# A change to a kernel

A Trainium2 kernel in raw Bass. Each change is traced through the code before it is run; then its result is given, and at the end why.

## The inputs

From the reference program:

~~~python
D_MODEL = 1024
BATCH = 1
SEQ = 512
DEPTH = 1
NSA_HEADS = 8
NSA_GROUPS = 2
HEADS_PER_GROUP = NSA_HEADS // NSA_GROUPS
HEAD_DIM = 64
NSA_WIDTH = NSA_HEADS * HEAD_DIM
KV_WIDTH = NSA_GROUPS * HEAD_DIM
CMP_BLOCK = 32
CMP_STRIDE = 16
CMP_HIDDEN = 256
SEL_BLOCK = 64
SEL_TOPK = 16
WINDOW = 512
Q_BLOCK = 64
ROPE_THETA = 10000.0
FORCED_SCORE = 1.0e4
NEG = -1.0e30
S5_WIDTH = D_MODEL // 2
S5_GROUP = 16
S5_GROUPS = S5_WIDTH // S5_GROUP
S5_STATE = 64
DT_MIN = 1.0e-3
DT_MAX = 1.0e-1
N_BRANCHES = 2
RMS_EPS = 1.0e-6
D_IN = NSA_WIDTH + 6 * KV_WIDTH + 3 * NSA_HEADS + NSA_WIDTH + 2 * S5_WIDTH + N_BRANCHES * D_MODEL
kernel_name = "hybrid_nsa_s5_gated_block"
~~~

The reference program's inputs, by name, type and shape:

~~~text
x: float32 [1, 512, 1024]
norm_g: float32 [1, 1024]
w_in: float32 [1, 1024, 4888]
cmp_pos_k: float32 [1, 32, 64]
cmp_pos_v: float32 [1, 32, 64]
cmp_w1_k: float32 [1, 2048, 256]
cmp_w2_k: float32 [1, 256, 64]
cmp_w1_v: float32 [1, 2048, 256]
cmp_w2_v: float32 [1, 256, 64]
s5_lam_re: float32 [1, 32, 64]
s5_lam_im: float32 [1, 32, 64]
s5_log_dt: float32 [1, 32]
s5_b_re: float32 [1, 32, 64, 16]
s5_b_im: float32 [1, 32, 64, 16]
s5_c_re: float32 [1, 32, 16, 64]
s5_c_im: float32 [1, 32, 16, 64]
s5_d: float32 [1, 512]
w_glu: float32 [1, 512, 512]
b_glu: float32 [1, 512]
w_proj_nsa: float32 [1, 512, 1024]
w_proj_s5: float32 [1, 512, 1024]
w_out: float32 [1, 1024, 1024]
final_g: float32 [1024]
~~~

## The kernel

This version passes the check below. Parts that the changes do not touch are left out, as marked.

~~~python
from contextlib import ExitStack
import concourse.bass as bass
from concourse import mybir
F32 = mybir.dt.float32
F32R = mybir.dt.float32r
ALU = mybir.AluOpType
ACT = mybir.ActivationFunctionType
AX_X = mybir.AxisListType.X
P = 128
T, D = 512, 1024
NT = T // P
KT = D // P
HEADS, GROUPS, DH = 8, 2, 64
HPG = HEADS // GROUPS
NC = 32
S5W = 512
SG, SC, SN = 32, 16, 64
CH = 4
NCH = T // CH
RUN, NRUN = 8, NCH // 8
RUN2 = 4
GP = SG // 2
EPS = 1.0e-6
BIG = 1.0e30
TWO_PI = 6.283185307179586
MAGIC = 12582912.0
PI_A, PI_B = 6.28125, 0.0019340515136718750
PI_C = TWO_PI - PI_A - PI_B
COL = dict(q=0, kc=512, vc=640, ksl=768, vsl=896, kwi=1024, vwi=1152, gl=1280, gn=1304, u=1816, gs=2328,
           mga=2840, mgb=3864)
VAL_N = 2 * P + 3 * HEADS
NRAW, NSPLIT = 3, 2
BLK = 1024
def weight_blocks():
    b = [(f"u{t}", 1) for t in range(4)] + [(f"q{t}", 1) for t in range(4)]
    b += [(n, 1) for n in ("ksl", "kwi", "kc", "vc", "val0", "val1", "val2")]
    b += [(f"w1k{i}", 0) for i in range(4)] + [(f"w1v{i}", 0) for i in range(4)]
    b += [(n, 1) for n in ("gs0", "gs1", "gs2", "gs3", "gn0", "gn1", "glu0", "gn2", "glu1", "gn3")]
    for dp in range(4):
        b += [(f"pb{dp}", 1), (f"mgb{2 * dp}", 1), (f"mgb{2 * dp + 1}", 1)]
        b += [(f"pa{dp}", 1), (f"mga{2 * dp}", 1), (f"mga{2 * dp + 1}", 1)]
    b += [(f"wo{q}_{h}", 1) for q in range(4) for h in range(2)]
    return b
F_LOW_AFTER = ["gn2", "glu1", "gn3", "pb0"]
O_LOW_AFTER = ["gn2", "gn3", "mgb0", "mgb1"]
def two_tiles(step, steps):
    k = steps.index(step)
    return 2 * k, 2 * k + 1
TILE_SETS = ((3,), (0, 1), (2,))
def attention_steps():
    return [(r, b, tiles) for r in range(HPG) for b in range(2) for tiles in TILE_SETS]
def width(tiles):
    return sum(P * (i + 1) for i in tiles)
def tile_offsets(tiles):
    return [(i, width(tiles[:k])) for k, i in enumerate(tiles)]
VAL_KT = [(0, 3), (3, 6), (6, 8)]
FILL = dict(gn0=(0, 3), gn1=(5, 8), glu0=(10, 11), glu1=(12, 13), gn2=(15, 18), glu2=(19, 20), glu3=(21, 22), gn3=(24, 26))
def fill_pieces():
    at = {}
    for job, (s0, s1) in FILL.items():
        n = 4 if job[:3] == "glu" else KT
        cuts = [n * k // (s1 - s0 + 1) for k in range(s1 - s0 + 2)]
        for k in range(s1 - s0 + 1):
            at[s0 + k] = (job, cuts[k], cuts[k + 1])
    return at
D_TERM_AT, GELU_AT, Z_SPLIT_AT = (4, 5), (5, 6), (6, 7)
LAG = 3
def bank_plan():
    uses, reads, jobs = [0] * 8, [0] * 8, {}
    def use(job, bank, nreads=1, nfills=1):
        before = reads[bank]
        uses[bank] += nfills
        reads[bank] += nreads
        jobs[job] = (bank, before, uses[bank], reads[bank])
    ring = [0]
    def pj(job, nreads=1, banks=tuple(range(8))):
        use(job, banks[ring[0] % len(banks)], nreads)
        ring[0] += 1
    for kt in range(KT):
# ... lines 80 to 115 left out
    NS = len(steps)
# ... lines 117 to 126 left out
        for job in FILL:
# ... lines 128 to 131 left out
        for kind in ("B", "MB", "A", "MA"):
            for d in (2 * dp, 2 * dp + 1):
                pj(f"{kind}{d}")
    for q in range(4):
        for m in range(2):
            pj(f"W{q}_{m}")
    return jobs
def build_program(nc, a, out):
    blocks = weight_blocks()
    block_at = {n: k for k, (n, _) in enumerate(blocks)}
# ... lines 142 to 148 left out
    NS = len(steps)
    pieces = fill_pieces()
    rows_before = [2 * sum(len(t) for _, _, t in steps[:s]) for s in range(NS + 1)]
    J = bank_plan()
    ctx = ExitStack()
    with ctx:
        def sb(name, shape, dt=F32):
            return ctx.enter_context(nc.sbuf_tensor(name, shape, dt))
        def shared(name, size, *sets):
            made = {}
            for tensors in sets:
                with ExitStack() as once:
                    for n, shape, dt in tensors:
                        made[n] = once.enter_context(nc.sbuf_tensor(n, shape, dt))
            sb(name, [P, size])
            return made
        hT_hi = sb("hT_hi", [P, KT, T], F32R)
        hT_lo = sb("hT_lo", [P, KT, T], F32R)
        raw = sb("raw", [P, NRAW, BLK])
        w_hi = sb("w_hi", [P, NSPLIT, BLK], F32R)
        w_lo = sb("w_lo", [P, NSPLIT, BLK], F32R)
# ... lines 170 to 173 left out
        x_sb, u_perm, probT, r_sb = (m[n] for n in ("x_sb", "u_perm", "probT", "r_sb"))
        qr = sb("qr", [P, HPG, T])
# ... lines 176 to 179 left out
        bb, kr, gfin = m["bb"], m["kr"], m["gfin"]
# ... lines 181 to 191 left out
        W, pb_sb, U_sh, Y_sb, oT_hi, oT_lo = (
            m[n] for n in ("W", "pb_sb", "U_sh", "Y_sb", "oT_hi", "oT_lo"))
# ... lines 194 to 198 left out
        b_rows, E, WT, prob, m_hi = m["b_rows"], (m["E_re"], m["E_nim"]), m["WT"], m["prob"], m["m_hi"]
# ... lines 200 to 203 left out
        X, z_hi, z_lo, m_lo = m["X"], m["z_hi"], m["z_lo"], m["m_lo"]
# ... lines 205 to 210 left out
        TT, yT, f_hi, f_lo = (m[n] for n in ("TT", "yT", "f_hi", "f_lo"))
# ... lines 212 to 222 left out
        CT = sb("CT", [P, 2, GP, SC])
# ... lines 224 to 242 left out
        rms = sb("rms", [P, 6, NT])
        ssq4 = sb("ssq4", [P, NT, 4])
        bank = [ctx.enter_context(nc.psum_tensor(f"bank{i}", [P, 512], F32)) for i in range(8)]
# ... lines 246 to 250 left out
        def power_table(tile, n):
            first, count = table_at[n]
            return tile[:, first:first + 2 * count * GP].rearrange("p (r k q) -> p r k q", r=2, k=count)
        pw_sb, pq_sb, ps_sb = (power_table(powers_sb, n) for n in ("pw", "pq", "ps"))
        pw, pq, ps = (power_table(bank[7], n) for n in ("pw", "pq", "ps"))
        def sem(name):
            return ctx.enter_context(nc.semaphore(name))
# ... lines 258 to 263 left out
        hi_done, lo_done, part_used = (sem(n) for n in ("w_hi_done", "w_lo_done", "w_part_used"))
# ... lines 265 to 277 left out
        bias_done, th_done, f_split, oT_split, m_split, r_done, fin_sq, fin_var, fin_sqrt, rg_done, root_done, stored = (sem(n) for n in (
            "half_bias_done", "tanh_done", "f_split", "oT_split", "merged_split", "residual_done", "final_squares", "final_variance",
            "final_sqrt", "times_gain", "final_root", "stored"))
        y_ready = [sem(f"out{i}_ready") for i in range(NT)]
        zhi_done, fhi_done = sem("z_hi_done"), sem("f_hi_done")
        kc_zero = sem("kcT_zeroed")
        ohi_done = sem("oT_hi_done")
        inv_done = sem("inverse_root_done")
        u_scr = nc.dram_tensor("u_scratch", (S5W, CH, NCH), F32, kind="Internal").ap()
        y_scr = nc.dram_tensor("y_scratch", (S5W, CH, NCH), F32, kind="Internal").ap()
        w4 = W[:, :, :, :].rearrange("p (q r) e c -> p r q e c", r=2)
        def bk(job):
            return bank[J[job][0]]
        def open_bank(eng, job):
            b, before, _, _ = J[job]
            if before:
                eng.wait_ge(drained[b], before)
        def fill(ins, job):
            ins.then_inc(filled[J[job][0]], 1)
        def wait_fill(eng, job):
            b, _, fills, _ = J[job]
            eng.wait_ge(filled[b], fills)
        def drain(ins, job):
            ins.then_inc(drained[J[job][0]], 1)
        def wait_drained(eng, job):
            b, _, _, reads = J[job]
            eng.wait_ge(drained[b], reads)
        def last_job(name):
# ... lines 306 to 312 left out
                return f"M{base[2].upper()}{n}"
            if name[:3] == "w1k" or name[:3] == "w1v":
                return f"H{name[2].upper()}" if name[3] == "3" else None
            if name[:2] == "wo":
                return f"W{name[2]}_1" if name[4] == "1" else None
            if base == "val":
                return f"V{NT - 1}" if n == "2" else None
            return name
        part_at = {n: k + 1 for k, n in enumerate(n for n, _ in blocks if last_job(n) is None)}
        def wait_used(eng, name):
            if last_job(name) is None:
                eng.wait_ge(part_used, part_at[name])
            else:
                wait_fill(eng, last_job(name))
        raw_count, count = {}, [0] * NRAW
        for k, (n, _) in enumerate(blocks):
            count[k % NRAW] += 32 if n[:3] == "val" or n[:2] in ("gn", "pa") else 16
            raw_count[n] = count[k % NRAW]
        def slot(name):
            return split_at[name] % NSPLIT
        def block_source(name):
            w_in = a["w_in"][0]
            if name[:3] == "w1k" or name[:3] == "w1v":
                w, i = a["cmp_w1_" + name[2]][0], int(name[3])
                return w.rearrange("(kt p) n -> p kt n", p=P)[:, 4 * i:4 * i + 4, :], (4, 256)
            if name[:3] == "glu":
                i = int(name[3])
                return a["w_glu"][0].rearrange("(kt p) n -> p kt n", p=P)[:, :, 256 * i:256 * i + 256], (4, 256)
            if name[:2] in ("pa", "pb"):
                w, i = a["w_proj_nsa" if name[1] == "a" else "w_proj_s5"][0], int(name[2])
                return w.rearrange("(kt p) n -> p kt n", p=P)[:, :, 256 * i:256 * i + 256], (4, 256)
            if name[:2] == "wo":
                q, h = int(name[2]), int(name[4])
                w = a["w_out"][0].rearrange("(kt p) n -> p kt n", p=P)
                return w[:, 4 * h:4 * h + 4, 256 * q:256 * q + 256], (4, 256)
            w = w_in.rearrange("(kt p) n -> p kt n", p=P)
            base = name.rstrip("0123456789")
            n = int(name[len(base):] or 0)
            if base == "val":
                k0, k1 = VAL_KT[n]
                return w[:, k0:k1, :], (k1 - k0, VAL_N)
            return w[:, :, COL[base] + P * n:COL[base] + P * n + P], (KT, P)
        def view(buf, s, dims):
            return buf[:, s, 0:dims[0] * dims[1]].rearrange("p (k n) -> p k n", n=dims[1])
        def wdims(name):
            return block_source(name)[1]
        ctx.enter_context(nc.allow_non_contiguous_dma(reason="small parameter vectors, one element per partition"))
        block = ctx.enter_context(nc.Block())
        @block.sync
        def _(sp):
            for i in range(NT):
                sp.dma_start(x_sb[:, i, :], a["x"][0, P * i:P * i + P, :]).then_inc(x_in[i], 16)
            def u_to_scratch():
                for t in range(4):
                    wait_drained(sp, f"u{t}")
                    sp.dma_start(u_scr[P * t:P * t + P], u_perm[:, t]).then_inc(u_out, 16)
            def u_from_scratch():
                sp.wait_ge(u_out, 64)
                for m in range(4):
                    wait_drained(sp, f"WT{m}")
                wait_drained(sp, "KR")
                by_pos = u_scr.rearrange("(q r c) s k -> r s c q k", r=2, c=SC)
                for par in range(2):
                    for e in range(CH):
                        row = SN * par + SC * e
                        sp.dma_start(U_sh[row:row + SC], by_pos[par, CH - 1 - e]).then_inc(u_in, 16)
            def y_through_scratch():
                for m in range(8):
                    wait_drained(sp, f"Y{m}")
                by_pos = y_scr.rearrange("(q r c) s k -> r s c q k", r=2, c=SC)
                for par in range(2):
                    for j in range(CH):
                        row = SN * par + SC * j
                        sp.dma_start(by_pos[par, j], Y_sb[row:row + SC]).then_inc(y_out, 16)
                sp.wait_ge(y_out, 16 * 2 * CH)
                sp.dma_start(yT[:, :, :], y_scr.rearrange("(t p) s k -> p t (s k)", p=P)).then_inc(y_in, 16)
            def load(dst, src, s):
                sp.dma_start(dst, src).then_inc(s, 16)
            def parameter_rows():
                sp.dma_start(dt_in[0:GP, :], a["s5_log_dt"][0].rearrange("(q r) -> q r", r=2)).then_inc(dt_row_in, 16)
                for r, n in enumerate(("s5_lam_re", "s5_lam_im")):
                    sp.dma_start(par_rows[0:GP, r, :], a[n][0].rearrange("(q r) p -> q (r p)", r=2)).then_inc(rows_in, 16)
                for r, n in enumerate(("cmp_pos_k", "cmp_pos_v")):
                    sp.dma_start(par_rows[0:GP, 3 + r, :], a[n][0].rearrange("(k j) d -> k (j d)", j=2)).then_inc(rows_in, 16)
                for r, n in enumerate(("s5_d", "b_glu")):
                    sp.dma_start(par_rows[0:4, 5 + r, :], a[n][0].rearrange("(t p) -> t p", p=P)).then_inc(rows_in, 16)
                for r, n in enumerate(("s5_b_re", "s5_b_im")):
                    sp.dma_start(b_rows[0:GP, r], a[n][0].rearrange("(q r) p c -> q (r p) c", r=2)).then_inc(b_in, 16)
            def small_loads():
                for r, n in enumerate(("s5_c_re", "s5_c_im")):
                    load(c_nat[:, r], a[n][0].rearrange("g c p -> (g c) p").rearrange("(t q) p -> q t p", q=P), c_in)
                load(shift[:, :, :], a["shift"], consts_in)
                load(rope[:, :, :], a["rope"], consts_in)
                load(causal[:, :], a["causal"], consts_in)
                load(cmask[:, :, :, :], a["cmask"], consts_in)
                for r, n in enumerate("kv"):
                    load(w2[:, r], a["cmp_w2_" + n][0].rearrange("(h p) d -> p h d", p=P), cmp_in)
            for k, (name, split) in enumerate(blocks):
# ... lines 411 to 444 left out
                if name == "pb1":
                    sp.wait_ge(oT_split, 4)
                    sp.dma_start(r_sb[:, :, :], a["x"][0].rearrange("(i p) d -> p i d", p=P)).then_inc(x_again, 16)
                    sp.dma_start(gfin[:, :], a["final_g"].partition_broadcast(P)).then_inc(gfin_in, 16)
            for i in range(NT):
                sp.wait_ge(y_ready[i], 1)
                sp.dma_start(out[0, P * i:P * i + P, :], r_sb[:, i, :]).then_inc(stored, 16)
            sp.wait_ge(stored, 16 * NT)
        @block.gpsimd
        def _(pl):
            pl.wait_ge(dt_row_in, 16)
            nc.gpsimd.tensor_copy(par_rows[0:GP, 2, :].rearrange("p (r n) -> p r n", r=2),
                                  dt_in[0:GP, :].unsqueeze(2).broadcast_to((GP, 2, SN))).then_inc(dt_spread, 1)
            nc.gpsimd.memset(flat_k[:, :, :, NC - 1:NC], 0.0).then_inc(flat_zero, 1)
            nc.gpsimd.memset(kcT[:, :, :], 0.0).then_inc(kc_zero, 1)
            nc.gpsimd.memset(flat_v[:, :, :, NC - 1:NC], 0.0).then_inc(flat_zero, 1)
            def low_part(lo, whole, hi, tiles, ready, signal):
                for t in tiles:
                    pl.wait_ge(ready, t + 1)
                    nc.gpsimd.tensor_tensor(lo[:, t, :], whole[:, t, :], hi[:, t, :].bitcast(F32),
                                            ALU.subtract).then_inc(signal, 1)
            for j, name in enumerate(split_names):
                if j == 0:
                    pl.wait_ge(xs_done, NT - 1)
                pl.wait_ge(hi_done, j + 1)
                dims, k = wdims(name), block_at[name]
                w = view(raw, k % NRAW, dims)
                nc.gpsimd.tensor_tensor(view(w_lo, j % NSPLIT, dims), w, view(w_hi, j % NSPLIT, dims).bitcast(F32),
                                        ALU.subtract).then_inc(lo_done, 1)
                if name == "glu0":
                    low_part(z_lo, z, z_hi, range(4), zhi_done, z_split)
                if name in O_LOW_AFTER:
                    c = O_LOW_AFTER.index(name)
                    pl.wait_ge(ohi_done, c + 1)
                    nc.gpsimd.tensor_tensor(oT_lo[:, c, :], tmp[:, 1, :], oT_hi[:, c, :].bitcast(F32),
                                            ALU.subtract).then_inc(oT_split, 1)
                if name in F_LOW_AFTER:
                    low_part(f_lo, z, f_hi, [F_LOW_AFTER.index(name)], fhi_done, f_split)
                if name == "val0":
                    wait_fill(pl, "KR")
                    nc.gpsimd.memset(v_blk[:, :, :], 0.0).then_inc(vz_done, 1)
        @block.scalar
        def _(ac):
            ac.dma_start(ident[:, :], a["ident"]).then_inc(ident_in, 16)
            ac.dma_start(g_in[:, :], a["norm_g"][0].rearrange("(k p) -> p k", p=P)).then_inc(g_in_loaded, 16)
            def split_hi(j):
                name = split_names[j]
                dims, k = wdims(name), block_at[name]
                ac.wait_ge(raw_full[k % NRAW], raw_count[name])
                if j >= NSPLIT:
                    wait_used(ac, split_names[j - NSPLIT])
                nc.scalar.activation(view(w_hi, j % NSPLIT, dims), view(raw, k % NRAW, dims), ACT.Copy)\
                    .then_inc(hi_done, 1)
            def after(name):
                if split_at[name] + NSPLIT < len(split_names):
                    split_hi(split_at[name] + NSPLIT)
            def evacuate(job, dst, src, func=ACT.Copy, **kw):
                wait_fill(ac, job)
                drain(nc.scalar.activation(dst, src, func, **kw), job)
            ac.wait_ge(ident_in, 16)
            nc.scalar.activation(rms[:, 5, 0:2], ident[:, 0:2], ACT.Sqrt)
            def square(i):
                ac.wait_ge(x_in[i], 16)
                junk = (qr, qn)[i // 2][:, 2 * (i % 2):2 * (i % 2) + 2, :].rearrange("p a b -> p (a b)")
                nc.scalar.activation(junk, x_sb[:, i, :], ACT.Square, accum_out=rms[:, 0, i:i + 1]).then_inc(ssq_done, 1)
            def root(m):
                two = slice(2 * m, 2 * m + 2)
                ac.wait_ge(var_done, m + 1)
                nc.scalar.activation(rms[:, 2, two], rms[:, 1, two], ACT.Sqrt).then_inc(sqrt_done, 1)
            for i in range(3):
                square(i)
# ... lines 516 to 518 left out
            split_hi(0)
            ac.wait_ge(inv_done, 2)
            nc.scalar.activation(x_sb[:, 3, :], x_sb[:, 3, :], ACT.Copy, scale=rms[:, 3, 3:4]).then_inc(xs3_done, 1)
            ac.wait_ge(g_in_loaded, 16)
            for kt in range(KT):
                wait_fill(ac, f"xT{kt}")
                nc.scalar.activation(hT_hi[:, kt, :], bk(f"xT{kt}")[:, :], ACT.Copy, scale=g_in[:, kt:kt + 1])\
                    .then_inc(hhi_done, 1)
            split_hi(1)
            wait_drained(ac, "PAR")
            nc.scalar.activation(s5p[:, 0, :], pcol[:, 2 * GP:3 * GP], ACT.Exp).then_inc(s5_dt, 1)
            ac.wait_ge(s5_arg, 1)
            nc.scalar.activation(s5p[:, 3, :], s5p[:, 1, :], ACT.Exp).then_inc(s5_act, 1)
            nc.scalar.activation(s5p[:, 4, :], s5p[:, 2, :], ACT.Sin).then_inc(s5_act, 1)
            nc.scalar.activation(s5p[:, 5, :], s5p[:, 2, :], ACT.Sin, scale=0.5).then_inc(s5_act, 1)
            for t in range(4):
                evacuate(f"u{t}", u_perm[:, t].rearrange("p s (j m) -> p s j m", m=NRUN),
                         bk(f"u{t}")[:, :].rearrange("p (m j s) -> p s j m", s=CH, j=RUN))
                after(f"u{t}")
            ac.wait_ge(bb_built, 2)
            for ri in range(2):
                for par in range(2):
# ... lines 541 to 579 left out
            for m in range(2):
                ac.wait_ge(cs_done, m + 1)
                e = e_cmp[:, 2 * m:2 * m + 2]
                nc.scalar.activation(e, e, ACT.Exp, scale=-1.0).then_inc(ce_done, 1)
            for m in range(8):
                evacuate(f"Y{m}", Y_sb[:, 2 * m:2 * m + 2, :].rearrange("p a b -> p (a b)"), bk(f"Y{m}")[:, 0:2 * NCH])
# ... lines 586 to 588 left out
            def tanh_free(user):
                if tanh_user[0]:
                    wait_drained(ac, tanh_user[0])
                tanh_user[0] = user
            def fill_part(job):
                kind, t = job[:-1], int(job[-1])
                wait_fill(ac, job)
                tanh_free(job)
                bias = half_bias[:, t:t + 1] if kind == "glu" else 0.0
                nc.scalar.activation(tmp[:, 0, :], bk(job)[:, :], ACT.Tanh, scale=0.5, bias=bias).then_inc(th_done, 1)
                if kind != "glu":
                    after(job)
                elif t % 2:
                    after(f"glu{t // 2}")
            def copy_probs(w):
                n = width(steps[w][2])
                if w >= 2:
                    ac.wait_ge(pv_done, 2 * (w - 1))
                evacuate(f"PT1_{w}", probT[:, 2 * (w % 2) + 1, 0:n], bk(f"PT1_{w}")[:, 0:n])
            ac.wait_ge(bias_done, 1)
            for s in range(NS + LAG + 1):
                w = s - LAG
                if 0 <= w < NS:
                    copy_probs(w)
                if s < NS:
                    for g in range(GROUPS):
                        wait_drained(ac, f"S{g}_{s}")
                        for k, (i, c) in enumerate(tile_offsets(steps[s][2])):
                            pi = prob[:, s % 4, g, c:c + P * (i + 1)]
                            nc.scalar.activation(pi, pi, ACT.Exp, scale=-1.0, bias=nmax[:, s % 4, g, k:k + 1],
                                                 accum_out=den[:, s % 4, g, k:k + 1]).then_inc(e_done, 1)
                if s in GELU_AT:
                    for t in two_tiles(s, GELU_AT):
                        ac.wait_ge(yd_done, t + 1)
                        nc.scalar.activation(z[:, t, :].rearrange("p (m j s) -> p s j m", s=CH, j=RUN),
                                             yT[:, t, :].rearrange("p (s j m) -> p s j m", j=RUN, m=NRUN),
# ... lines 625 to 627 left out
            for dp in range(4):
                for kind, user in (("MB", "B"), ("MA", "A")):
                    for d in (2 * dp, 2 * dp + 1):
                        if d % 2 == 0:
                            after(f"p{user.lower()}{dp}")
                        wait_fill(ac, f"{kind}{d}")
                        tanh_free(f"{user}{d}")
                        drain(nc.scalar.activation(tmp[:, 0, :], bk(f"{kind}{d}")[:, :], ACT.Tanh, scale=0.5), f"{kind}{d}")
                        after(f"mg{user.lower()}{d}")
            nc.scalar.activation(rms[:, 5, 2:4], ident[:, 0:2], ACT.Sqrt)
            for q in range(4):
                after(f"wo{q}_0")
                after(f"wo{q}_1")
                for m in range(2):
                    for i in (2 * m, 2 * m + 1):
                        ac.wait_ge(r_done, 2 * q + m + 1)
                        junk = (qr, z)[q // 2][:, 2 * (q % 2) + m, 256 * (i % 2):256 * (i % 2) + 256]
                        nc.scalar.activation(junk, r_sb[:, i, 256 * q:256 * q + 256], ACT.Square,
                                             accum_out=ssq4[:, i, q:q + 1]).then_inc(fin_sq, 1)
                    if q == 3:
                        ac.wait_ge(fin_var, m + 1)
                        two = slice(2 * m, 2 * m + 2)
                        nc.scalar.activation(rms[:, 2, two], rms[:, 1, two], ACT.Sqrt).then_inc(fin_sqrt, 1)
            for m in range(2):
                i = 2 * m + 1
                ac.wait_ge(rg_done, 4 + m)
                ac.wait_ge(root_done, m + 1)
                nc.scalar.activation(r_sb[:, i, :], r_sb[:, i, :], ACT.Copy, scale=rms[:, 3, i:i + 1]).then_inc(y_ready[i], 1)
        @block.tensor
        def _(pe):
            def mm3(dst, w, x, first, last):
                nc.tensor.matmul(dst, w[0], x[1], start=first, stop=False, skip_group_check=True)
                nc.tensor.matmul(dst, w[1], x[0], start=False, stop=False, skip_group_check=True)
                return nc.tensor.matmul(dst, w[0], x[0], start=False, stop=last, skip_group_check=True)
            def weights(name):
                pe.wait_ge(lo_done, split_at[name] + 1)
                dims = wdims(name)
                return [view(w, slot(name), dims) for w in (w_hi, w_lo)]
            def hT(kt, cols=slice(0, T)):
                return hT_hi[:, kt, cols], hT_lo[:, kt, cols]
            def channel_major(job, name, wait_hT=False, kts=(0, KT)):
                w = weights(name)
                if kts[0] == 0:
                    open_bank(pe, job)
                for kt in range(*kts):
                    if wait_hT:
                        wait_drained(pe, f"xT{kt}")
                    ins = mm3(bk(job)[:, :], [v[:, kt, :] for v in w], hT(kt), kt == 0, kt == KT - 1)
                if kts[1] == KT:
                    fill(ins, job)
            def half_block(job, name, x, cols, kts=(0, 4)):
                w = weights(name)
                if kts[0] == 0:
                    open_bank(pe, job)
                for kt in range(*kts):
                    ins = mm3(bk(job)[:, :], [v[:, kt, cols:cols + P] for v in w], [v[:, kt, :] for v in x], kt == 0, kt == 3)
                if kts[1] == 4:
                    fill(ins, job)
            def four_transposes(job, sources):
                open_bank(pe, job)
                for n, src in enumerate(sources):
                    ins = nc.tensor.transpose(bk(job)[:, P * n:P * n + P], src, ident[:, :])
                fill(ins, job)
# ... lines 691 to 853 left out
            def scores(s):
                r, b, tiles = steps[s]
                for g in range(GROUPS):
                    open_bank(pe, f"S{g}_{s}")
                for i, c in tile_offsets(tiles):
                    n = P * (i + 1)
                    for g in range(GROUPS):
                        rows = slice(DH * g, DH * g + DH)
                        ins = nc.tensor.matmul(bk(f"S{g}_{s}")[:, c:c + n], qr[rows, r, P * i:P * i + P],
                                               kr[rows, b, 0:n], start=True, stop=True, skip_group_check=True)
                        if i == tiles[-1]:
                            fill(ins, f"S{g}_{s}")
            def blocks_of(tiles):
                return [(kt, [(i, c) for i, c in tile_offsets(tiles) if i >= kt]) for kt in range(tiles[-1] + 1)]
# ... lines 868 to 929 left out
                    half_block(f"A{d}", f"pa{dp}", (oT_hi, oT_lo), P * (d % 2))
                for d in (2 * dp, 2 * dp + 1):
                    channel_major(f"MA{d}", f"mga{d}")
            for q in range(4):
                for h in range(2):
                    w = weights(f"wo{q}_{h}")
                    for m in range(2):
                        job = f"W{q}_{m}"
                        if h == 0:
                            open_bank(pe, job)
                        for ii in range(2):
                            i = 2 * m + ii
                            for kk in range(4):
                                kt = 4 * h + kk
                                pe.wait_ge(m_split, kt + 1) if q == 0 and m == 0 and ii == 0 else None
                                x = [v[:, kt, P * i:P * i + P] for v in (m_hi, m_lo)]
                                ins = mm3(bk(job)[:, 256 * ii:256 * ii + 256], x, [v[:, kk, :] for v in w],
                                          kt == 0 and ii == 0, kt == KT - 1)
                        if h == 1:
                            fill(ins, job)
                    if h == 0:
                        ins.then_inc(part_used, 1)
        @block.vector
        def _(ve):
            V = nc.vector
            chain = [0]
            def link(ins):
                chain[0] += 1
                ins.then_inc(dve, 1)
                ve.wait_ge(dve, chain[0])
            def tt(o, x, y, op):
                link(V.tensor_tensor(o, x, y, op))
            def ts(o, x, s1, s2, op0, op1=None):
                link(V.tensor_scalar(o, x, s1, s2, op0, op1) if op1 is not None else V.tensor_scalar(o, x, s1, None, op0))
            def stt(o, x, s, y, op0, op1):
                link(V.scalar_tensor_tensor(out=o, in0=x, scalar=s, in1=y, op0=op0, op1=op1))
            MUL, ADD, SUB = ALU.mult, ALU.add, ALU.subtract
            def variance(signal, i0, i1):
                V.tensor_scalar(rms[:, 1, i0:i1], rms[:, 0, i0:i1], 1.0 / D, EPS, MUL, ADD).then_inc(signal, 1)
            def inverse_root(signal_sqrt, count, i0, i1, signal):
                var, root, inv, t = (rms[:, n, i0:i1] for n in (1, 2, 3, 4))
                ve.wait_ge(signal_sqrt, count)
                link(V.reciprocal(inv, root))
                tt(t, inv, inv, MUL)
                tt(t, t, var, MUL)
                ts(t, t, -0.5, 1.5, MUL, ADD)
                V.tensor_tensor(inv, inv, t, MUL).then_inc(signal, 1)
                ve.wait_ge(signal, count)
            for m in range(2):
# ... lines 979 to 981 left out
                for i in (0, 1) if m == 0 else (2,):
                    V.tensor_scalar(x_sb[:, i, :], x_sb[:, i, :], rms[:, 3, i:i + 1], None, MUL).then_inc(xs_done, 1)
            ve.wait_ge(g_in_loaded, 16)
            for kt in range(KT):
# ... lines 986 to 1029 left out
            def per_channel(v):
                return v.unsqueeze(2).broadcast_to((P, GP, SC))
# ... lines 1032 to 1057 left out
            def products(n, re, im, cross, qs):
                shape = (P, GP // 2, n, SC)
                size = GP // 2 * n * SC
                pr, pi = (pw[:, r, 0:n, qs].rearrange("p k q -> p q k").unsqueeze(3).broadcast_to(shape) for r in range(2))
                xr, xi = (v[:, qs].unsqueeze(2).broadcast_to(shape) for v in (re, im))
                pa, pb = (t[:, 0:size].rearrange("p (q k c) -> p q k c", q=GP // 2, k=n) for t in (sx_a, pb_sb))
                link(V.tensor_tensor(pa, pr, xi if cross else xr, MUL))
                link(V.tensor_tensor(pb, pi, xr if cross else xi, MUL))
                return pa, pb
# ... lines 1067 to 1075 left out
            def build_e():
                for cross, op in ((False, ADD), (True, SUB)):
                    for h, qs in enumerate(halves):
                        pa, pb = products(CH, CT[:, 0], CT[:, 1], cross, qs)
                        V.tensor_tensor(E[int(cross)][:, qs], pa, pb, op).then_inc(e_built, 1)
                        ve.wait_ge(e_built, 2 * int(cross) + h + 1)
# ... lines 1082 to 1128 left out
            def per_group(v, width):
                return v.unsqueeze(1).unsqueeze(3).broadcast_to((P, 2, GP, width))
            def step(dst, src, power, width):
                n = 2 * GP * width
                ta, tb = (t[:, 0:n].rearrange("p (r b c) -> p r b c", r=2, b=GP) for t in (sx_a, sx_b))
                tt(ta, src, per_group(power[0], width), MUL)
                tt(tb, src, per_group(power[1], width), MUL)
                tt(dst, dst, ta, ADD)
                tt(dst[:, 0], dst[:, 0], tb[:, 1], SUB)
                tt(dst[:, 1], dst[:, 1], tb[:, 0], ADD)
# ... lines 1139 to 1222 left out
            def gate_pair(c):
                job = f"O{c}"
                ve.wait_ge(pv_done, 12 * (c + 1))
                wait_drained(ve, f"gn{c}")
                if c > 0:
                    ve.wait_ge(oT_split, c)
                drain(V.tensor_tensor(tmp[:, 1, :], bk(job)[:, :], sg_nsa[:, c % 2, :], MUL), job)
                wait_drained(ve, job)
                V.tensor_copy(oT_hi[:, c, :], tmp[:, 1, :]).then_inc(ohi_done, 1)
# ... lines 1232 to 1235 left out
            def masked(s, g):
                job = f"S{g}_{s}"
                wait_fill(ve, job)
                for k, (i, c) in enumerate(tile_offsets(steps[s][2])):
                    n = P * (i + 1)
                    drain(V.tensor_tensor_reduce(prob[:, s % 4, g, c:c + n], bk(job)[:, c:c + n], causal[:, T - n:T], 1.0,
                                                 3.0e38, ADD, ALU.min, nmax[:, s % 4, g, k:k + 1]), job)
            def copy_probs(w):
                n = width(steps[w][2])
                wait_fill(ve, f"PT0_{w}")
                if w >= 2:
                    ve.wait_ge(pv_done, 2 * (w - 1))
                drain(V.tensor_copy(probT[:, 2 * (w % 2), 0:n], bk(f"PT0_{w}")[:, 0:n]), f"PT0_{w}")
            def normalise(s):
                r, b, tiles = steps[s]
                ve.wait_ge(e_done, rows_before[s + 1])
                n = len(tiles)
                link(V.reciprocal(coef[:, s % 4, :, 0:n], den[:, s % 4, :, 0:n]))
                for g in range(GROUPS):
                    for k, (i, c) in enumerate(tile_offsets(tiles)):
                        pi = prob[:, s % 4, g, c:c + P * (i + 1)]
                        V.tensor_scalar(pi, pi, coef[:, s % 4, g, k:k + 1], gate[:, i, HPG * g + r, 1 + b:2 + b], MUL, MUL)\
                         .then_inc(p_done, 1)
# ... lines 1259 to 1286 left out
            for dp in range(4):
# ... lines 1288 to 1292 left out
                for d in (2 * dp, 2 * dp + 1):
# ... lines 1294 to 1300 left out
                    link(V.tensor_copy(m_hi[:, d, :], tmp[:, 3, :]))
                    V.tensor_tensor(m_lo[:, d, :], tmp[:, 3, :], m_hi[:, d, :].bitcast(F32), SUB).then_inc(m_split, 1)
                    ve.wait_ge(m_split, d + 1)
            ve.wait_ge(x_again, 16)
            ve.wait_ge(gfin_in, 16)
            def residual(q, m):
                job = f"W{q}_{m}"
                wait_fill(ve, job)
                r2 = r_sb[:, 2 * m:2 * m + 2, 256 * q:256 * q + 256]
                V.scalar_tensor_tensor(out=r2, in0=bk(job)[:, :].rearrange("p (i c) -> p i c", i=2), scalar=0.125,
                                       in1=r2, op0=MUL, op1=ADD).then_inc(r_done, 1)
            def times_gain(q, tiles):
                r = r_sb[:, tiles, 256 * q:256 * q + 256]
                n = tiles.stop - tiles.start
                V.tensor_tensor(r, r, gfin[:, 256 * q:256 * q + 256].unsqueeze(1).broadcast_to((P, n, 256)), MUL)\
                 .then_inc(rg_done, 1)
            for q in range(3):
                for m in range(2):
                    residual(q, m)
                ve.wait_ge(fin_sq, 4 * (q + 1))
                times_gain(q, slice(0, NT))
            residual(3, 0)
            for m in range(2):
                two = slice(2 * m, 2 * m + 2)
                ve.wait_ge(fin_sq, 12 + 2 * (m + 1))
                link(V.tensor_reduce(rms[:, 0, two], ssq4[:, two, :], AX_X, ALU.add))
                variance(fin_var, two.start, two.stop)
                times_gain(3, two)
                inverse_root(fin_sqrt, m + 1, two.start, two.stop, root_done)
                if m == 0:
                    residual(3, 1)
                i = 2 * m
                ve.wait_ge(rg_done, 4 + m)
                V.tensor_scalar(r_sb[:, i, :], r_sb[:, i, :], rms[:, 3, i:i + 1], None, MUL).then_inc(y_ready[i], 1)
def shape_constants():
    import numpy as np
    f = np.float32
    half = DH // 2
    inv_freq = f(10000.0) ** (-np.arange(half, dtype=f) / f(half))
    ang = np.arange(T, dtype=f)[None, :] * inv_freq[:, None]
    cos, sin = np.cos(ang).astype(f), np.sin(ang).astype(f)
    cos2, sin2 = np.tile(cos, (4, 1)), np.tile(np.concatenate([sin, -sin]), (2, 1))
    rope = np.stack([cos2 * f(-0.125), sin2 * f(-0.125), cos2, sin2], axis=1)
    causal = np.zeros((P, T), f)
    q, k = np.arange(P)[:, None], np.arange(P)[None, :]
    causal[:, T - P:] = np.where(k > q, f(BIG), f(0))
    t = (np.arange(NT)[None, :] * P + np.arange(P)[:, None])[:, :, None]
    c = np.arange(NC)[None, None, :]
    seen = (16 * c + 31 <= t) & (c < NC - 1)
    cmask = np.stack([seen.astype(f), np.where(seen, f(0), f(BIG))], axis=1)
    half_of = np.arange(P) // SN
    shift = np.stack([np.eye(P, k=SC * (CH - 1 - j), dtype=f) * (half_of[:, None] == half_of[None, :]) for j in range(CH - 1)],
                     axis=1).astype(f)
    return {"ident": np.eye(P, dtype=f), "shift": shift, "rope": rope.astype(f), "causal": causal, "cmask": cmask}
_INS = ["x", "norm_g", "w_in", "cmp_pos_k", "cmp_pos_v", "cmp_w1_k", "cmp_w2_k", "cmp_w1_v", "cmp_w2_v", "s5_lam_re",
        "s5_lam_im", "s5_log_dt", "s5_b_re", "s5_b_im", "s5_c_re", "s5_c_im", "s5_d", "w_glu", "b_glu", "w_proj_nsa",
        "w_proj_s5", "w_out", "final_g"]
def kernel(**inputs):
# ... lines 1359 to 1364 left out
    for name, v in given.items():
        v = np.ascontiguousarray(v)
        arrays[f"in_{name}"] = v
        args[name] = nc.dram_tensor(f"in_{name}", v.shape, mybir.dt.from_np(v.dtype), kind="ExternalInput").ap()
    out = nc.dram_tensor("out_0", (1, T, D), F32, kind="ExternalOutput").ap()
# ... lines 1370 to 1373 left out
~~~

## The check

Each version is built for the chip and then run in the instruction-level simulator with its race detector on. The run must end, and the outputs must be finite and agree with the reference within bounds. A version can fail by a data race, a semaphore race, a deadlock, NaN or inf, wrong values, a read of memory that it has not written, or a refusal by the build. The simulator fills memory that was never written with NaN and refuses most reads of bytes that still belong to an earlier tile.

## Change 1, to the kernel above

~~~diff
--- before.py
+++ after.py
@@ -39,7 +39,8 @@
     for dp in range(4):
         b += [(f"pb{dp}", 1), (f"mgb{2 * dp}", 1), (f"mgb{2 * dp + 1}", 1)]
         b += [(f"pa{dp}", 1), (f"mga{2 * dp}", 1), (f"mga{2 * dp + 1}", 1)]
-    b += [(f"wo{q}_{h}", 1) for q in range(4) for h in range(2)]
+    b += [(f"wa{n}", 1) for n in range(4)]
+    b += [(f"wo{q}_{h}", 1) for q in (2, 3) for h in range(2)]
     return b
 F_LOW_AFTER = ["gn2", "glu1", "gn3", "pb0"]
 O_LOW_AFTER = ["gn2", "gn3", "mgb0", "mgb1"]
@@ -132,9 +133,12 @@
         for kind in ("B", "MB", "A", "MA"):
             for d in (2 * dp, 2 * dp + 1):
                 pj(f"{kind}{d}")
-    for q in range(4):
-        for m in range(2):
-            pj(f"W{q}_{m}")
+    for i in range(NT):
+        pj(f"WA{i}", 0)
+    for m in range(2):
+        pj(f"W2_{m}")
+    for i in range(NT):
+        pj(f"W3_{i}")
     return jobs
 def build_program(nc, a, out):
     blocks = weight_blocks()
@@ -278,7 +282,8 @@
         bias_done, th_done, f_split, oT_split, m_split, r_done, fin_sq, fin_var, fin_sqrt, rg_done, root_done, stored = (sem(n) for n in (
             "half_bias_done", "tanh_done", "f_split", "oT_split", "merged_split", "residual_done", "final_squares", "final_variance",
             "final_sqrt", "times_gain", "final_root", "stored"))
-        y_ready = [sem(f"out{i}_ready") for i in range(NT)]
+        y_ready = [sem(f"out{i}_low_ready") for i in range(NT)]
+        y_high_ready = [sem(f"out{i}_high_ready") for i in range(NT)]
         zhi_done, fhi_done = sem("z_hi_done"), sem("f_hi_done")
         kc_zero = sem("kcT_zeroed")
         ohi_done = sem("oT_hi_done")
@@ -313,8 +318,12 @@
                 return f"M{base[2].upper()}{n}"
             if name[:3] == "w1k" or name[:3] == "w1v":
                 return f"H{name[2].upper()}" if name[3] == "3" else None
-            if name[:2] == "wo":
-                return f"W{name[2]}_1" if name[4] == "1" else None
+            if base == "wa":
+                return f"WA{NT - 1}" if n == "3" else None
+            if name[:3] == "wo2":
+                return "W2_1" if name[4] == "1" else None
+            if name[:3] == "wo3":
+                return f"W3_{NT - 1}"
             if base == "val":
                 return f"V{NT - 1}" if n == "2" else None
             return name
@@ -341,6 +350,9 @@
             if name[:2] in ("pa", "pb"):
                 w, i = a["w_proj_nsa" if name[1] == "a" else "w_proj_s5"][0], int(name[2])
                 return w.rearrange("(kt p) n -> p kt n", p=P)[:, :, 256 * i:256 * i + 256], (4, 256)
+            if name[:2] == "wa":
+                n = int(name[2])
+                return a["w_out"][0].rearrange("(kt p) n -> p kt n", p=P)[:, 2 * n:2 * n + 2, 0:512], (2, 512)
             if name[:2] == "wo":
                 q, h = int(name[2]), int(name[4])
                 w = a["w_out"][0].rearrange("(kt p) n -> p kt n", p=P)
@@ -356,6 +368,11 @@
             return buf[:, s, 0:dims[0] * dims[1]].rearrange("p (k n) -> p k n", n=dims[1])
         def wdims(name):
             return block_source(name)[1]
+        def split_views(name):
+            dims = wdims(name)
+            if name == "wo3_1":
+                return [f[:, 0:2, :].rearrange("p a t -> p (a t)").rearrange("p (k n) -> p k n", n=dims[1]) for f in (f_hi, f_lo)]
+            return [view(w, slot(name), dims) for w in (w_hi, w_lo)]
         ctx.enter_context(nc.allow_non_contiguous_dma(reason="small parameter vectors, one element per partition"))
         block = ctx.enter_context(nc.Block())
         @block.sync
@@ -448,8 +465,10 @@
                     sp.dma_start(gfin[:, :], a["final_g"].partition_broadcast(P)).then_inc(gfin_in, 16)
             for i in range(NT):
                 sp.wait_ge(y_ready[i], 1)
-                sp.dma_start(out[0, P * i:P * i + P, :], r_sb[:, i, :]).then_inc(stored, 16)
-            sp.wait_ge(stored, 16 * NT)
+                sp.dma_start(out[0, P * i:P * i + P, 0:512], r_sb[:, i, 0:512]).then_inc(stored, 16)
+                sp.wait_ge(y_high_ready[i], 1)
+                sp.dma_start(out[0, P * i:P * i + P, 512:1024], r_sb[:, i, 512:1024]).then_inc(stored, 16)
+            sp.wait_ge(stored, 2 * 16 * NT)
         @block.gpsimd
         def _(pl):
             pl.wait_ge(dt_row_in, 16)
@@ -467,9 +486,8 @@
                 if j == 0:
                     pl.wait_ge(xs_done, NT - 1)
                 pl.wait_ge(hi_done, j + 1)
-                dims, k = wdims(name), block_at[name]
-                w = view(raw, k % NRAW, dims)
-                nc.gpsimd.tensor_tensor(view(w_lo, j % NSPLIT, dims), w, view(w_hi, j % NSPLIT, dims).bitcast(F32),
+                hi, lo = split_views(name)
+                nc.gpsimd.tensor_tensor(lo, view(raw, block_at[name] % NRAW, wdims(name)), hi.bitcast(F32),
                                         ALU.subtract).then_inc(lo_done, 1)
                 if name == "glu0":
                     low_part(z_lo, z, z_hi, range(4), zhi_done, z_split)
@@ -491,9 +509,11 @@
                 name = split_names[j]
                 dims, k = wdims(name), block_at[name]
                 ac.wait_ge(raw_full[k % NRAW], raw_count[name])
-                if j >= NSPLIT:
+                if name == "wo3_1":
+                    wait_fill(ac, "B7")
+                elif j >= NSPLIT:
                     wait_used(ac, split_names[j - NSPLIT])
-                nc.scalar.activation(view(w_hi, j % NSPLIT, dims), view(raw, k % NRAW, dims), ACT.Copy)\
+                nc.scalar.activation(split_views(name)[0], view(raw, k % NRAW, dims), ACT.Copy)\
                     .then_inc(hi_done, 1)
             def after(name):
                 if split_at[name] + NSPLIT < len(split_names):
@@ -635,24 +655,27 @@
                         drain(nc.scalar.activation(tmp[:, 0, :], bk(f"{kind}{d}")[:, :], ACT.Tanh, scale=0.5), f"{kind}{d}")
                         after(f"mg{user.lower()}{d}")
             nc.scalar.activation(rms[:, 5, 2:4], ident[:, 0:2], ACT.Sqrt)
-            for q in range(4):
-                after(f"wo{q}_0")
-                after(f"wo{q}_1")
-                for m in range(2):
-                    for i in (2 * m, 2 * m + 1):
-                        ac.wait_ge(r_done, 2 * q + m + 1)
-                        junk = (qr, z)[q // 2][:, 2 * (q % 2) + m, 256 * (i % 2):256 * (i % 2) + 256]
-                        nc.scalar.activation(junk, r_sb[:, i, 256 * q:256 * q + 256], ACT.Square,
-                                             accum_out=ssq4[:, i, q:q + 1]).then_inc(fin_sq, 1)
-                    if q == 3:
-                        ac.wait_ge(fin_var, m + 1)
-                        two = slice(2 * m, 2 * m + 2)
-                        nc.scalar.activation(rms[:, 2, two], rms[:, 1, two], ACT.Sqrt).then_inc(fin_sqrt, 1)
-            for m in range(2):
-                i = 2 * m + 1
-                ac.wait_ge(rg_done, 4 + m)
-                ac.wait_ge(root_done, m + 1)
-                nc.scalar.activation(r_sb[:, i, :], r_sb[:, i, :], ACT.Copy, scale=rms[:, 3, i:i + 1]).then_inc(y_ready[i], 1)
+            def square(n, i, cols):
+                junk = (qr, z)[n % 2][:, i, 0:cols.stop - cols.start]
+                nc.scalar.activation(junk, r_sb[:, i, cols], ACT.Square, accum_out=ssq4[:, i, n:n + 1]).then_inc(fin_sq, 1)
+            for n in range(4):
+                after(f"wa{n}")
+            for i in range(NT):
+                ac.wait_ge(r_done, i + 1)
+                square(0, i, slice(0, 512))
+            after("wo2_0")
+            after("wo2_1")
+            for i in range(NT):
+                ac.wait_ge(r_done, NT + 1 + i // 2)
+                square(1, i, slice(512, 768))
+            for i in range(NT):
+                ac.wait_ge(r_done, NT + 3 + i)
+                square(2, i, slice(768, 1024))
+                ac.wait_ge(fin_var, i + 1)
+                nc.scalar.activation(rms[:, 2, i:i + 1], rms[:, 1, i:i + 1], ACT.Sqrt).then_inc(fin_sqrt, 1)
+                ac.wait_ge(root_done, i + 1)
+                nc.scalar.activation(r_sb[:, i, 512:1024], r_sb[:, i, 512:1024], ACT.Copy, scale=rms[:, 3, i:i + 1])\
+                    .then_inc(y_high_ready[i], 1)
         @block.tensor
         def _(pe):
             def mm3(dst, w, x, first, last):
@@ -661,8 +684,7 @@
                 return nc.tensor.matmul(dst, w[0], x[0], start=False, stop=last, skip_group_check=True)
             def weights(name):
                 pe.wait_ge(lo_done, split_at[name] + 1)
-                dims = wdims(name)
-                return [view(w, slot(name), dims) for w in (w_hi, w_lo)]
+                return split_views(name)
             def hT(kt, cols=slice(0, T)):
                 return hT_hi[:, kt, cols], hT_lo[:, kt, cols]
             def channel_major(job, name, wait_hT=False, kts=(0, KT)):
@@ -930,25 +952,44 @@
                     half_block(f"A{d}", f"pa{dp}", (oT_hi, oT_lo), P * (d % 2))
                 for d in (2 * dp, 2 * dp + 1):
                     channel_major(f"MA{d}", f"mga{d}")
-            for q in range(4):
-                for h in range(2):
-                    w = weights(f"wo{q}_{h}")
-                    for m in range(2):
-                        job = f"W{q}_{m}"
-                        if h == 0:
-                            open_bank(pe, job)
-                        for ii in range(2):
-                            i = 2 * m + ii
-                            for kk in range(4):
-                                kt = 4 * h + kk
-                                pe.wait_ge(m_split, kt + 1) if q == 0 and m == 0 and ii == 0 else None
-                                x = [v[:, kt, P * i:P * i + P] for v in (m_hi, m_lo)]
-                                ins = mm3(bk(job)[:, 256 * ii:256 * ii + 256], x, [v[:, kk, :] for v in w],
-                                          kt == 0 and ii == 0, kt == KT - 1)
-                        if h == 1:
-                            fill(ins, job)
+            def merged(kt, i):
+                return [v[:, kt, P * i:P * i + P] for v in (m_hi, m_lo)]
+            for n in range(4):
+                w = weights(f"wa{n}")
+                for i in range(NT):
+                    if n == 0:
+                        open_bank(pe, f"WA{i}")
+                    for kk in range(2):
+                        kt = 2 * n + kk
+                        if i == 0:
+                            pe.wait_ge(m_split, kt + 1)
+                        ins = mm3(bk(f"WA{i}")[:, :], merged(kt, i), [v[:, kk, :] for v in w], kt == 0, kt == KT - 1)
+                    if n == 3:
+                        fill(ins, f"WA{i}")
+                if n < 3:
+                    ins.then_inc(part_used, 1)
+            for h in range(2):
+                w = weights(f"wo2_{h}")
+                for m in range(2):
+                    job = f"W2_{m}"
                     if h == 0:
-                        ins.then_inc(part_used, 1)
+                        open_bank(pe, job)
+                    for ii in range(2):
+                        for kk in range(4):
+                            kt = 4 * h + kk
+                            ins = mm3(bk(job)[:, 256 * ii:256 * ii + 256], merged(kt, 2 * m + ii), [v[:, kk, :] for v in w],
+                                      kt == 0 and ii == 0, kt == KT - 1)
+                    if h == 1:
+                        fill(ins, job)
+                if h == 0:
+                    ins.then_inc(part_used, 1)
+            w = weights("wo3_0"), weights("wo3_1")
+            pe.wait_ge(r_done, NT)
+            for i in range(NT):
+                open_bank(pe, f"W3_{i}")
+                for kt in range(KT):
+                    ins = mm3(bk(f"W3_{i}")[:, 0:256], merged(kt, i), [v[:, kt % 4, :] for v in w[kt // 4]], kt == 0, kt == KT - 1)
+                fill(ins, f"W3_{i}")
         @block.vector
         def _(ve):
             V = nc.vector
@@ -1303,35 +1344,34 @@
                     ve.wait_ge(m_split, d + 1)
             ve.wait_ge(x_again, 16)
             ve.wait_ge(gfin_in, 16)
-            def residual(q, m):
-                job = f"W{q}_{m}"
+            def residual(job, tiles, cols):
                 wait_fill(ve, job)
-                r2 = r_sb[:, 2 * m:2 * m + 2, 256 * q:256 * q + 256]
-                V.scalar_tensor_tensor(out=r2, in0=bk(job)[:, :].rearrange("p (i c) -> p i c", i=2), scalar=0.125,
+                n, width = tiles.stop - tiles.start, cols.stop - cols.start
+                r2 = r_sb[:, tiles, cols]
+                V.scalar_tensor_tensor(out=r2, in0=bk(job)[:, 0:n * width].rearrange("p (i c) -> p i c", i=n), scalar=0.125,
                                        in1=r2, op0=MUL, op1=ADD).then_inc(r_done, 1)
-            def times_gain(q, tiles):
-                r = r_sb[:, tiles, 256 * q:256 * q + 256]
-                n = tiles.stop - tiles.start
-                V.tensor_tensor(r, r, gfin[:, 256 * q:256 * q + 256].unsqueeze(1).broadcast_to((P, n, 256)), MUL)\
-                 .then_inc(rg_done, 1)
-            for q in range(3):
-                for m in range(2):
-                    residual(q, m)
-                ve.wait_ge(fin_sq, 4 * (q + 1))
-                times_gain(q, slice(0, NT))
-            residual(3, 0)
+            def times_gain(tiles, cols):
+                r = r_sb[:, tiles, cols]
+                n, width = tiles.stop - tiles.start, cols.stop - cols.start
+                V.tensor_tensor(r, r, gfin[:, cols].unsqueeze(1).broadcast_to((P, n, width)), MUL).then_inc(rg_done, 1)
+            for i in range(NT):
+                residual(f"WA{i}", slice(i, i + 1), slice(0, 512))
             for m in range(2):
-                two = slice(2 * m, 2 * m + 2)
-                ve.wait_ge(fin_sq, 12 + 2 * (m + 1))
-                link(V.tensor_reduce(rms[:, 0, two], ssq4[:, two, :], AX_X, ALU.add))
-                variance(fin_var, two.start, two.stop)
-                times_gain(3, two)
-                inverse_root(fin_sqrt, m + 1, two.start, two.stop, root_done)
-                if m == 0:
-                    residual(3, 1)
-                i = 2 * m
-                ve.wait_ge(rg_done, 4 + m)
-                V.tensor_scalar(r_sb[:, i, :], r_sb[:, i, :], rms[:, 3, i:i + 1], None, MUL).then_inc(y_ready[i], 1)
+                ve.wait_ge(fin_sq, 2 * m + 2)
+                times_gain(slice(2 * m, 2 * m + 2), slice(0, 512))
+            for m in range(2):
+                residual(f"W2_{m}", slice(2 * m, 2 * m + 2), slice(512, 768))
+            ve.wait_ge(fin_sq, 2 * NT)
+            times_gain(slice(0, NT), slice(512, 768))
+            for i in range(NT):
+                residual(f"W3_{i}", slice(i, i + 1), slice(768, 1024))
+                ve.wait_ge(fin_sq, 2 * NT + i + 1)
+                link(V.tensor_reduce(rms[:, 0, i:i + 1], ssq4[:, i:i + 1, 0:3], AX_X, ALU.add))
+                variance(fin_var, i, i + 1)
+                times_gain(slice(i, i + 1), slice(768, 1024))
+                ve.wait_ge(rg_done, 4 + i)
+                inverse_root(fin_sqrt, i + 1, i, i + 1, root_done)
+                V.tensor_scalar(r_sb[:, i, 0:512], r_sb[:, i, 0:512], rms[:, 3, i:i + 1], None, MUL).then_inc(y_ready[i], 1)
 def shape_constants():
     import numpy as np
     f = np.float32
~~~

### Trace

**Step 1. The hunks in order.**
- `weight_blocks`: eight `wo` blocks become `wa0..3`, `wo2_0/1`, `wo3_0/1`; still eight.
- `bank_plan`: `WA0..3` (0 reads), `W2_0/1`, `W3_0..3`; ten jobs instead of eight.
- Semaphores: `y_ready` renamed, four `y_high_ready` added.
- `last_job`: new mappings for `wa`, `wo2`, `wo3`.
- `block_source`: `wa{n}` is (2, 512) from `w_out`.
- `split_views`: `wo3_1` lives in `f_hi`/`f_lo` tiles 0 and 1.
- SP: two stores per tile, `stored` to 128.
- Pool and ACT splits use `split_views`; the `wo3_1` split waits for `B7`.
- ACT tail: new `square`, junk in `qr`/`z`, per-tile root and high-half scale.
- PE: `weights`, then WA, W2, W3 loops.
- DVE: `residual`, `times_gain` and the tail with new counts.

**Step 2. Banks.** Is any bank overwritten before it is read? The ring steps one bank per `pj`, and dp=3 makes eight jobs in the order B6, B7, MB6, MB7, A6, A7, MA6, MA7. So, calling B6's bank b, WA0..3 take b..b+3, W2 takes b+4 and b+5, W3_0 and W3_1 take b+6 and b+7, W3_2 and W3_3 return to b and b+1. `open_bank("W3_2")` waits only for the drains up to B6, since WA has zero planned reads and `residual` increments `r_done`, not `drained`. The reuse is covered by `pe.wait_ge(r_done, NT)`: four `r_done` increments come first, from WA0..WA3 in DVE order. Had WA kept one read, that wait would never be met; the 0 is what matches. The W2 and W3 reads are counted but nobody opens their banks again. Closed.

**Step 3. Fill counts.** WA0 is fill k of bank b and W3_2 is fill k+1. `wait_fill` for WA0 on DVE is passed before W3_2 starts, because of the same `r_done` wait. Only PE increments `filled`, so no wait is met by a foreign increment.

**Step 4. Accumulation.** WA: `kt == 0` starts each of four banks once, at n=0; three more visits continue to kt=7. Four groups in four banks do not clear each other. W2 has two column halves in one bank: start only at `kt == 0 and ii == 0`. The Trainium skill's PSUM page says this first matmul clears the bits of the whole bank, so the ii=1 half overwrites at its first write and adds afterwards. W3 uses columns 0:256, one group per bank. The WA output is 512 fp32, exactly one bank.

**Step 5. Weight slots and part counts.** New entries with `last_job` None are wa0, wa1, wa2, wo2_0, and PE increments `part_used` in that order (`if n < 3`, then `if h == 0`). Four, as before with wo0_0..wo3_0. ACT: `after("wa0")` splits wa2, waiting for wa0; wa1 leads to wa3; `after("wa2")` splits wo2_0 after wa2; `after("wa3")` splits wo2_1 after WA3's fill, whose matmul is the last user of wa3. `after("wo2_0")` splits wo3_0 after wo2_0's part. `after("wo2_1")` splits wo3_1. Later `after` calls do not exist. wa0 and wa1 are split by `after("mga6")` and `after("mga7")`, as their two predecessors.

**Step 6. f_hi and f_lo as weight storage.** Does anything still read f there? Readers are Pool's `low_part(f_lo, z, f_hi, ...)` and PE's B jobs. The partly omitted PE lines presumably name f as B's operand; the printed A line is the analogue with `oT_hi`. B7 is the last B job, its fill sits on the last matmul, and MATMULs complete in program order. ACT waits for that fill before writing f_hi; Pool writes f_lo only after `hi_done` of this split. The region's printed names are TT, yT, f_hi, f_lo; all earlier stages. Shape: 2 × 512 = 1024 = 4 × 256, contiguous, and f_hi is bitcast to F32 by existing code, so its type serves matmuls. PE waits for `lo_done` in `weights("wo3_1")`. Who wrote the bytes before the read is thus ACT and Pool. Closed.

**Step 7. Raw blocks.** Eight blocks before and after, so `k % NRAW` is unchanged; `wa` counts 16. The loading lines are left out; `block_source` supplies the shape [P, 2, 512].

**Step 8. Could PE, ACT and DVE block each other?** ACT runs all four `after(wa)` before the first square; these need only PE and the raw loads. PE's WA needs `m_split` up to 8, produced by DVE before its tail. DVE residual WA needs fills only. Then ACT squares (r_done 1..4), `after("wo2_0")` needs PE's wo2_0, which was split earlier. PE's W3 needs r_done 4, already independent of ACT. No cycle.

**Step 9. fin_sq and r_done.** r_done: 4 WA, 6 after W2, 7+i after W3_i. ACT waits i+1; 5,5,6,6; 7+i. Exact. fin_sq: 4, 8, 9+i. DVE waits 2 and 4 before the low gains, 8 before the gain of 512:768, 9+i before the reduce. Each gain follows the squares of those columns, so no value is scaled before it is squared. Each such wait also implies the residual's completion, through r_done and ACT.

**Step 10. Junk overlap.** Square 0 writes `qr[:, i, 0:512]` and square 2 writes `qr[:, i, 0:256]`. Two writes on ACT: ordered? Square 2 waits r_done 7+i, whose increment DVE issues after `fin_sq >= 8`. That covers all squares 0 and 1. Square 1 uses z, last read for f_lo, long before.

**Step 11. Tail of a tile.** `ssq4` columns 0:3 are written and 0:3 reduced; column 3 is never read. For i=0: reduce (linked), variance gives fin_var 1, gain raises rg_done from 3 to 4, wait 4; ACT roots to fin_sqrt 1; inverse root gives root_done 1. For i=3: rg_done 7, wait 4+3. ACT's high scale follows `root_done`, issued by DVE after the rg_done wait, so both high gains are complete. DVE scales 0:512 while ACT scales 512:1024: disjoint bytes. The variance is read by DVE again after fin_sqrt, which follows fin_var.

**Step 12. Stores.** `y_ready[i]` has only DVE's increment, `y_high_ready[i]` only ACT's. SP stores 0:512 and 512:1024, 8 × 16 = 128, equal to `2 * 16 * NT`.

**Step 13. Names and operands.** ACT's second `square` replaces the first after its calls are done. `width` is local inside the two DVE helpers. `residual` has one PSUM input and one SBUF input; 0.125 is an immediate. Four more semaphores are a small growth.

**Step 14. Forecast.** No fault was found. The riskiest new access is the WA0 bank being overwritten by W3_2, closed by `pe.wait_ge(r_done, NT)`; next is `f_hi`, closed by `wait_fill(ac, "B7")`. The remaining doubt lies in the omitted load loop and part of `last_job`. The version should pass.

Verdict before the run: it passes the check (chance of passing: 88 in 100).

### Result

The version passed the check. It also gave the right result on a Trainium2 chip.

## Why change 1 passed

A near version deadlocked:

~~~text
DeadlockException: Deadlock detected!
simulate(): machine quiescent with 52 timeline(s) still parked — deadlock:
  core 0 I-1042: parked on SemWait { wait: SyncWait { sync_type: semaphore, id: 176, ant_name: Some("residual_done"), wait_mode: sem_ge_imm, wait_value: Some(9), wait_reg: None }, receive_overhead_ns: 8 }
  core 0 I-263: parked on SemWait { wait: SyncWait { sync_type: semaphore, id: 185, ant_name: Some("out2_low_ready"), wait_mode: sem_ge_imm, wait_value: Some(1), wait_reg: None }, receive_overhead_ns: 0 }
[cut]
~~~

From that version to this one:

~~~diff
--- before.py
+++ after.py
@@ -135,5 +135,5 @@
                 pj(f"{kind}{d}")
     for i in range(NT):
-        pj(f"WA{i}")
+        pj(f"WA{i}", 0)
     for m in range(2):
         pj(f"W2_{m}")
@@ -985,4 +985,5 @@
                     ins.then_inc(part_used, 1)
             w = weights("wo3_0"), weights("wo3_1")
+            pe.wait_ge(r_done, NT)
             for i in range(NT):
                 open_bank(pe, f"W3_{i}")
~~~

The riskiest place is the reuse of the banks of `WA0` and `WA1` by `W3_2` and `W3_3`, eight jobs later in the ring. `residual` increments `r_done`, never `drained`. So `pj(f"WA{i}", 0)` plans no read, `open_bank("W3_2")` waits only for the drains up to `B6`, and `pe.wait_ge(r_done, NT)` makes PE wait until all four WA residuals have read their banks: the first four `r_done` increments are those. The rule comes from the code: where a bank is opened again, a planned read must have a matching `drained` increment, and a bank read under another semaphore needs a wait on that one, direct or implied by other waits.

The near version had `pj(f"WA{i}")`, one planned read that nothing increments. W3_0 and W3_1 use the banks of `MA6` and `MA7` and go ahead, giving `r_done` 8 (4 WA, 2 W2, 2 W3). `open_bank("W3_2")` can never pass. The message fits: a wait for `residual_done` at 9, which is `NT + 3 + 2` for tile 2, and `out2_low_ready` at 1. PE's own parked wait is likely in the cut part. The 0 removes the deadlock; the added wait states the ordering of read and overwrite on PE itself, although `weights("wo3_0")` already implies it, since ACT splits `wo3_0` only after its waits for `r_done` 1 to 4. The 0 without that wait was not run.

The trace in hindsight. Step 2 decided it: it placed `W3_2` on WA0's bank, matched the 0 to `residual`'s lack of a `drained` increment, named a wait that orders the reuse, and said that "Had WA kept one read, that wait would never be met", which is the near version's deadlock. One sentence is false: step 8 says that PE's W3 is "already independent of ACT", but W3 needs `wo3_0` and `wo3_1`, which ACT splits only after its first four squares, and the `r_done` 4 it waits for needs ACT's splits of the `wa` blocks. There is still no cycle, because of PE and DVE these splits need only work that comes before W3. Step 6 rests on left-out PE lines ("presumably name f as B's operand"), and steps 7 and 14 name the unprinted load loop and part of `last_job`. The simulator pass settles these, and the absence of a deadlock, for the check; the right result on the chip is reported separately.

To carry over. When a job joins a rotating bank plan, check that each read it plans is matched by an increment of the semaphore the next opener waits on; if nothing increments that semaphore for the read, plan no read and find the wait, direct or implied, on the semaphore its reader signals before the bank is reused.
